# Decoder layer: latent attention, gated recurrent mixer, and mixture-of-experts feed-forward

A Trainium2 kernel in Tile, and a series of changes to it. Each change is traced through the code, then its result is given.

The kernel keeps the residual `xs` in SBUF, runs attention and the mixer in a first phase, then routes 256 tokens to 32 experts sorted by token count. Expert work is interleaved from two generators: `HEAVY` runs the dense expert, then the busiest ranks with hi/lo split weights, while `LIGHT` runs four ranks at a time in quarters of the partitions. Expert weights arrive by SP DMAs that keep code order, into nine `u8` slots (seven become a reused ring) and seven `u8b` slots. TensorE accumulates into eight PSUM banks, ScalarE and VectorE split weights and evacuate results, and the framework's tile dependencies order them. Tokens beyond a rank's capacity are handled by a final runtime loop over `n_spill`.

## The inputs

The reference program's inputs, by name, type and shape:

~~~text
x: float32 [1, 256, 2048]
c: float32 [1, 2048]
positions: int32 [1, 256]
w_ada: float32 [1, 2048, 12288]
b_ada: float32 [1, 12288]
norm_mix_g: float32 [1, 2048]
w_in: float32 [1, 2048, 9040]
q_a_norm_g: float32 [1, 512]
w_uq: float32 [1, 512, 1536]
kv_a_norm_g: float32 [1, 256]
w_ukv: float32 [1, 256, 2048]
q_norm_g: float32 [1, 192]
k_norm_g: float32 [1, 192]
conv_w: float32 [1, 4, 2048]
conv_b: float32 [1, 2048]
b_mlstm_gates: float32 [1, 2, 8]
mlstm_norm_g: float32 [1, 1024]
w_proj_a: float32 [1, 1024, 2048]
w_proj_b: float32 [1, 1024, 2048]
w_out: float32 [1, 2048, 2048]
norm_ffn_g: float32 [1, 2048]
w_group: float32 [1, 2048, 4]
b_group: float32 [1, 4]
w_router: float32 [1, 2048, 32]
b_router: float32 [1, 32]
w_gate_e: float32 [1, 32, 2048, 512]
w_up_e: float32 [1, 32, 2048, 512]
w_down_e: float32 [1, 32, 512, 2048]
~~~

## The kernel

This version passes the check below. Parts that the changes do not touch are left out, as marked.

~~~python
from contextlib import ExitStack
import numpy as np
import concourse.bass as bass
import concourse.tile as tile
from concourse import mybir
from concourse._compat import with_exitstack
F32 = mybir.dt.float32
F32R = mybir.dt.float32r
I32 = mybir.dt.int32
U32 = mybir.dt.uint32
AF = mybir.ActivationFunctionType
ALU = mybir.AluOpType
AX = mybir.AxisListType
PSUM = bass.MemoryType.PSUM
P = 128
T = 256
D = 2048
KT = D // P
H = 8
EPS = 1e-6
NE = 32
NEG = -1.0e30
HEAD_QK = 4
A2_BUFS = 40
B2 = 12
SKIP = [1, 1]
RING = 7
HTURN = [1, 3]
HEAVY_RATE = 1.5
AHEAD = 6
ADA_NUM, ADA_DEN = 3, 7
GATE_AHEAD = 4
HEAD_N = 7 + HEAD_QK
def _slots(*spec):
    out, n = {}, 0
    for name, w in spec:
        out[name] = slice(n, n + w)
        n += w
    return out, n
COLS, NCOLS = _slots(("b_ada", 96), ("mix_g", 16), ("qa_g", 4), ("kva_g", 2), ("qn_g", 1), ("qr_g", 1), ("kn_g", 1),
                     ("kr_g", 1), ("conv_w", 64), ("conv_b", 16), ("ml_g", 8), ("ffn_g", 16), ("gate_b", 16),
                     ("route_b", 36), ("inv", 1), ("cond", 16))
CONST, NCONST = _slots(("ident", 128), ("ones", 128), ("ustrict", 128), ("iota1", 128), ("giota", 32), ("eiota", 32),
                       ("ltmask", 32), ("static", 32), ("ecol", 1), ("scol", 1))
MASKS, NMASKS = _slots(("causal", 128), ("mask_st", 384), ("upper", 256), ("rot", 128), ("dup", 128), ("sel8", 64))
DENSE = 0
HEAVY = [("dense", 0), ("stack", 1, 1), ("stack", 2, 1)]
LIGHT = [("stack", r, 4) for r in (3, 7, 11, 15, 19, 23)]
LAST = ("stack", 27, 4)
@with_exitstack
def decoder_layer_kernel(ctx, tc, xT, c, pos, cols_d, const_d, mask_d, w_ada, w_head, w_half, w_blk, w_mlv, w_pa, w_pb, w_out,
                         w_uq, w_ukv, w_rt, w_gu, w_dn, outT):
    nc = tc.nc
    act, vec, pe, pool = nc.scalar, nc.vector, nc.tensor, nc.gpsimd
    ctx.enter_context(tc.manual_schedule(engines={mybir.EngineType.SP}))
    keep = ctx.enter_context(tc.tile_pool(name="keep", bufs=1))
    psum = ctx.enter_context(tc.tile_pool(name="psum", bufs=8, space=PSUM))
    big = ctx.enter_context(tc.tile_pool(name="big", bufs=9))
    w4 = ctx.enter_context(tc.tile_pool(name="w4", bufs=3))
    def bank(name):
        return psum.tile([P, 512], F32, name=name, tag="bank")
    def u8(name, dt=F32):
        return big.tile([P, 2048], dt, name=name, tag="u8")
    def flat(x):
        return x.rearrange("p a t -> p (a t)")
    def by2(x):
        return x.rearrange("p (a t) -> p a t", t=T)
    xs = keep.tile([P, KT, T], F32, name="xs")
    cols = keep.tile([P, NCOLS], F32, name="cols")
    const = keep.tile([P, NCONST], F32, name="const")
    mod = keep.tile([P, 96], F32, name="mod")
    gs = keep.tile([P, 2, KT], F32, name="gs")
    bada1 = keep.tile([P, 96], F32, name="bada1")
    epsc = keep.tile([P, 1], F32, name="epsc")
    rstd2 = keep.tile([P, T], F32, name="rstd2")
    lsb = keep.tile([36, T], F32, name="lsb")
    lcol = keep.tile([36, 1], F32, name="lcol")
    lg = keep.tile([P, 2, 40], F32, name="lg")
    def col(name, i=0, n=1, p0=0, p1=P):
        s = COLS[name].start + i
        return cols[p0:p1, s:s + n]
    def con(name, a=0, b=None, p1=P):
        s = CONST[name]
        return const[:p1, s.start + a:(s.stop if b is None else s.start + b)]
    ident, ones = con("ident"), con("ones")
    cond = u8("cond")
    nc.sync.dma_start(cond, c.to_broadcast([P, D]))
    nc.scalar.dma_start(cols, cols_d)
    nc.scalar.dma_start(const, const_d)
    act.activation(cond, cond, AF.Silu)
    for i in range(2):
        nc.sync.dma_start(xs[:, 8 * i:8 * i + 8], xT[:, 8 * i:8 * i + 8])
    vec.memset(epsc, EPS)
    pool.memset(lg, NEG)
    vec.tensor_scalar(bada1, col("b_ada", 0, 96), 1.0, None, op0=ALU.add)
    def ada(i):
        raw = u8("raw")
        nc.sync.dma_start(raw, w_ada[i])
        vec.scalar_tensor_tensor(raw, raw, 1.0, cond, op0=ALU.mult, op1=ALU.mult, accum_out=mod[:, i:i + 1])
    def ada_bias(a, b):
        vec.tensor_tensor(mod[:, a:b], mod[:, a:b], col("b_ada", a, b - a), op=ALU.add)
    def ada_gain(which, k0, k1, base, g):
        s = slice(base + k0, base + k1)
        if k1 - k0 == 1:
            vec.tensor_scalar(gs[:, which, k0:k1], mod[:, s], bada1[:, s], col(g, k0), op0=ALU.add, op1=ALU.mult)
        else:
            vec.tensor_tensor(gs[:, which, k0:k1], mod[:, s], bada1[:, s], op=ALU.add)
            vec.tensor_tensor(gs[:, which, k0:k1], gs[:, which, k0:k1], col(g, k0, k1 - k0), op=ALU.mult)
    def rsqrt(out, ssum, n):
        act.activation(out, ssum, AF.Ln, bias=epsc, scale=1.0 / n)
        act.activation(out, out, AF.Exp, scale=-0.5)
    phase_a = ExitStack()
    a1 = phase_a.enter_context(tc.tile_pool(name="a1", bufs=1))
    a2 = phase_a.enter_context(tc.tile_pool(name="a2", bufs=A2_BUFS))
    masks = a1.tile([P, NMASKS], F32, name="masks")
    nc.scalar.dma_start(masks, mask_d)
    def msk(name, a=0, b=None, p1=P):
        s = MASKS[name]
        return masks[:p1, s.start + a:(s.stop if b is None else s.start + b)]
    def t2(name, dt=F32):
        return a2.tile([P, 512], dt, name=name, tag="t2")
    def pair(name, dt=F32):
        return by2(t2(name, dt))
    def split(raw):
        n = raw.shape[-1]
        hi = w4.tile([P, 1024], F32R, name="whi", tag="whi")[:, :n]
        lo = w4.tile([P, 1024], F32R, name="wlo", tag="wlo")[:, :n]
        act.activation(hi, raw, AF.Copy)
        vec.tensor_tensor(lo, raw, hi.bitcast(F32), op=ALU.subtract)
        return hi, lo
    def split_act(src, name):
        hi, lo = pair(name + "h", F32R), pair(name + "l", F32R)
        act.activation(hi, src, AF.Copy)
        vec.tensor_tensor(lo, src, hi.bitcast(F32), op=ALU.subtract)
        return hi, lo
    def mm3(out, wh, wl, xh, xl, first, last):
        pe.matmul(out, wh, xh, start=first, stop=False)
        pe.matmul(out, wh, xl, start=False, stop=False)
        pe.matmul(out, wl, xh, start=False, stop=last)
# ... lines 140 to 152 left out
    def hhk(k):
        return hh[k // 8][:, k % 8]
    def hlk(k):
        return hl[k // 8][:, k % 8]
# ... lines 157 to 161 left out
    def step():
        while side:
            try:
                next(side[0])
                return
            except StopIteration:
                side.pop(0)
    def tick():
        ticks[0] += 1
        step()
        if headless[0] and rest_ada and (ticks[0] * ADA_NUM) // ADA_DEN > ((ticks[0] - 1) * ADA_NUM) // ADA_DEN:
            i = rest_ada.pop(0)
            ada(i)
            ada_done.get(i, lambda: None)()
    def emit():
        w, fn, after = pend.pop(0)
        fn(*w)
        if after:
            after()
        tick()
    def push(raw, fn, after=None):
        pend.append((split(raw), fn, after))
        if len(pend) > 1:
            emit()
    def flush():
        while pend:
            emit()
    def load(src):
        raw = u8("raw")
        nc.sync.dma_start(raw, src)
        return raw
    def push_block(raw, out, kt, xh, xl, after=None):
        for h in range(kt // 8):
            def fn(wh, wl, h=h):
                for k in range(8):
                    n = h * 8 + k
                    s = slice(k * P, (k + 1) * P)
                    mm3(out, wh[:, s], wl[:, s], xh(n), xl(n), n == 0, n == kt - 1)
            push(raw[:, h * 1024:(h + 1) * 1024], fn, after if h == kt // 8 - 1 else None)
    def evac(src, name, gain=None):
        t = t2(name)
        if gain:
            act.activation(t, src, AF.Identity, scale=col(gain))
        else:
            act.activation(t, src, AF.Copy)
        return by2(t)
    def square(src):
        t = t2("sq")
        act.activation(t, src, AF.Square)
        return by2(t)
# ... lines 212 to 214 left out
    def half_pair(src, half, after):
        raw = load(src[half])
        b = bank("hp")
        for i in range(2):
            push_block(raw[:, i * 1024:(i + 1) * 1024], b[:, i * T:(i + 1) * T], 8, lambda k: hhk(k + 8 * half),
                       lambda k: hlk(k + 8 * half), (lambda: after(b)) if i else None)
# ... lines 221 to 237 left out
    def keep_part(*keys):
        def after(bs):
            for key, b in zip(keys, bs if isinstance(bs, list) else [bs]):
                part[key] = t2("part")
                act.activation(part[key], b, AF.Copy)
        return after
    def add_part(*keys, then=None):
        def after(bs):
            for key, b in zip(keys, bs if isinstance(bs, list) else [bs]):
                vec.tensor_tensor(part[key], b, part[key], op=ALU.add)
            if then:
                then()
        return after
    def first_halves():
        for i in range(6):
            half_pair(w_half[i], 0, keep_part(("qk", i)))
            yield
        for nh in range(2):
            yield from v_half(nh, 0, keep_part(("v", nh, 0), ("v", nh, 1)))
        for i in range(4):
            half_pair(w_half[6 + i], 0, keep_part(("o", i)))
            yield
    trig = t2("trig")
    cs, sn = trig[:, :T], trig[:, T:]
    def rope_tables():
        pi = a2.tile([P, T], I32, name="pi", tag="t2")
# ... lines 264 to 301 left out
    def after_head():
        headless[0] = True
        side.extend([head_out(), lora_norm(), k_rope()])
    rope_tables()
    def conv_pair(i):
        for j in range(2):
            conv(HEAD_QK + 2 * i + j, part["qk", i][:, j * T:(j + 1) * T])
            yield
# ... lines 310 to 339 left out
    SC = 192.0 ** -0.5
    def sel(h):
        return con("ident", h, h + 1, p1=8).to_broadcast([8, P])
# ... lines 343 to 355 left out
    def q_rope(i):
        yield
        qr[i] = rope(qr[i], 2)
        yield
# ... lines 360 to 364 left out
                def fn(wh, wl, b=b):
                    for j in range(2):
                        for k in range(4):
                            s = slice(j * 512 + k * P, j * 512 + (k + 1) * P)
                            xh, xl = cn[k // 2]
                            mm3(b[:, j * T:(j + 1) * T], wh[:, s], wl[:, s], xh[:, k % 2], xl[:, k % 2], k == 0, k == 3)
# ... lines 371 to 391 left out
    rq = a1.tile([P, 2, 8], F32, name="rq")
    def qk_scale():
        rows = []
        for which in "qk":
            r = a2.tile([8, T], F32, name="rrow", tag="t2")
# ... lines 397 to 420 left out
            def fn(wh, wl, bs=bs):
                for i in range(4):
                    for k in range(2):
                        s = slice(i * 256 + k * P, i * 256 + (k + 1) * P)
                        mm3(bs[i // 2][:, (i % 2) * T:(i % 2 + 1) * T], wh[:, s], wl[:, s], xh[:, k], xl[:, k], k == 0, k == 1)
            def after(bs=bs, half=half):
                for i in range(2):
                    s = square(bs[i])
                    kn[2 * half + i] = evac(bs[i], "kn", "kn_g")
                    side.append(head_stat("k", 2 * half + i, s, kro[1]))
# ... lines 431 to 434 left out
            def fn(wh, wl, vb=vb):
                for k in range(2):
                    ns = slice(k * 512, k * 512 + 512)
                    for tt in range(2):
                        ts = slice(tt * P, (tt + 1) * P)
                        pe.matmul(vb[tt], xh[:, k, ts], wh[:, ns], start=k == 0, stop=False)
                        pe.matmul(vb[tt], xl[:, k, ts], wh[:, ns], start=False, stop=False)
                        pe.matmul(vb[tt], xh[:, k, ts], wl[:, ns], start=False, stop=k == 1)
            def after(vb=vb):
                row = []
                for tt in range(2):
                    v = t2("vv")
                    act.activation(v, vb[tt], AF.Copy)
                    row.append(v)
                vv.append(row)
            push(raw[:, nh * 1024:(nh + 1) * 1024], fn, after)
    def vslice(v, st, h):
        return v[h // 4][st][:, (h % 4) * P:(h % 4 + 1) * P]
    oT = [None] * 4
    def score(out, h, ts, ns):
        pr = h // 2
        pe.matmul(out, qn[pr][:, h % 2, ts], kn[pr][:, h % 2, ns], start=True, stop=False)
        pe.matmul(out, qr[pr // 2][:, pr % 2, ts], kr[pr][:, h % 2, ns], start=False, stop=True)
    def softmax(s, h0, nh, w, tt):
        sv = s.rearrange("p (h w) -> p h w", w=w)
        mx = a1.tile([P, 8], F32, name="mx", bufs=4)
# ... lines 461 to 511 left out
    def ml_v():
        for nh in range(2):
            def then(nh=nh):
                mlv[nh] = [part["v", nh, 0], part["v", nh, 1]]
            for _ in v_half(nh, 1, add_part(("v", nh, 0), ("v", nh, 1), then=then)):
                pass
    ml = {}
    def ml_gates():
        li = a1.tile([P, 2, 8], F32, name="li")
        lf = a1.tile([P, 6, 16], F32, name="lf")
# ... lines 522 to 558 left out
        acol = a1.tile([P, 2, 8], F32, name="acol")
        vec.tensor_tensor(acol, cb[:, 0:16].rearrange("p (a h) -> p a h", h=8), li, op=ALU.add)
        sc = [a2.tile([8, 384], F32, name=f"sc{i}", tag="t2") for i in range(2)]
# ... lines 562 to 568 left out
        m = a2.tile([8, 384], F32, name="mrow", tag="t2")
        vec.tensor_copy(m[:, 0:T], sc[i][:, P:])
        vec.tensor_copy(m[:, T:], sc[i][:, T:384])
        em = a2.tile([8, T], F32, name="em", tag="t2")
# ... lines 573 to 581 left out
    def ml_heads():
# ... lines 583 to 609 left out
        dn = a2.tile([8, T], F32, name="dn", tag="t2")
# ... lines 611 to 614 left out
        for pr in range(4):
# ... lines 616 to 629 left out
            for i in range(2):
                vec.scalar_tensor_tensor(hn[pr][:, i], hn[pr][:, i], col("ml_g", 2 * pr + i), r[:, i * T:(i + 1) * T],
                                         op0=ALU.mult, op1=ALU.mult)
            hm[pr] = split_act(hn[pr], "hm")
            yield
    def pick(lst, i):
        return lambda k: lst[k // 2][i][:, k % 2]
    def pair_gemm(srcs, name, after):
        b = bank(name)
        for i in range(2):
            push_block(load(srcs[i]), b[:, i * T:(i + 1) * T], KT, hhk, hlk, (lambda: after(b)) if i else None)
    def proj_gemm(src, x, after):
        raw = load(src)
        b = bank("pjb")
        for i in range(2):
            push_block(raw[:, i * 1024:(i + 1) * 1024], b[:, i * T:(i + 1) * T], 8, pick(x, 0), pick(x, 1),
                       (lambda: after(b)) if i else None)
    firsts, n_first = first_halves(), 0
    for k in range(KT):
        ada(16 + k)
        ada(k)
        raw = u8("raw")[:, :HEAD_N * P]
        nc.sync.dma_start(raw, w_head[k])
        ada_gain(0, k, k + 1, 16, "mix_g")
        ada_bias(k, k + 1)
        hp = t2("hp")
        vec.scalar_tensor_tensor(hp[:, :T], xs[:, k], gs[:, 0, k:k + 1], rstd[:, :T], op0=ALU.mult, op1=ALU.mult)
        act.activation(hhk(k), hp[:, :T], AF.Identity, bias=mod[:, k:k + 1])
        vec.scalar_tensor_tensor(hlk(k), hp[:, :T], mod[:, k:k + 1], hhk(k).bitcast(F32), op0=ALU.add, op1=ALU.subtract)
        for j0, j1 in ((0, 6), (6, HEAD_N)):
            def fn(wh, wl, j0=j0, j1=j1, k=k):
                for j in range(j0, j1):
                    s = slice((j - j0) * P, (j - j0 + 1) * P)
                    mm3(hblk[j], wh[:, s], wl[:, s], hhk(k), hlk(k), k == 0 and j % 2 == 0,
                        k == KT - 1 and (j % 2 == 1 or j == HEAD_N - 1))
# ... lines 665 to 668 left out
    for _ in firsts:
        pass
    for i in range(6):
        half_pair(w_half[i], 1, add_part(("qk", i), then=lambda i=i: side.append(conv_pair(i))))
        if i == 3:
            q_gemm()
# ... lines 675 to 677 left out
    def gate_out(pr):
        def then():
            so[pr] = part["o", pr]
            act.activation(so[pr], so[pr], AF.Sigmoid)
        return add_part(("o", pr), then=then)
# ... lines 683 to 685 left out
    side.append(ml_heads())
    mixed, gated, mxs = [None] * 8, [None] * 8, [None] * 8
    def gate(i):
        store, pr = (mixed, i) if i < 8 else (gated, i - 8)
        def after(b):
            store[pr] = t2("mx")
            act.activation(store[pr], b, AF.Sigmoid)
        pair_gemm([w_blk[2 * i + j] for j in range(2)], "ga", after)
    def proj(i):
        pr = i % 8
        src, w = (oT, w_pa) if i < 8 else (hm, w_pb)
        def after(b):
            t = mixed[pr] if i < 8 else gated[pr]
            vec.tensor_tensor(t, b, t, op=ALU.mult)
            if i >= 8:
                vec.tensor_tensor(t, t, mixed[pr], op=ALU.add)
                mxs[pr] = split_act(by2(t), "mx")
        if pr == 0:
            while src[3] is None:
                step()
        proj_gemm(w[pr], src, after)
    for i in range(16 + GATE_AHEAD):
        if i < 16:
            gate(i)
        if i >= GATE_AHEAD:
            proj(i - GATE_AHEAD)
    wr = a1.tile([P, KT * 36], F32, name="wr")
    nc.scalar.dma_start(wr, w_rt)
    accs = t2("accs")
    lb = bank("lb")
    last = {}
    ahead = []
    def prefetch():
        n = len(ahead)
        ahead.append(load(w_gu[DENSE, n] if n < 8 else w_dn[DENSE, n - 8]))
    def logit(n, xg):
        yield
        pe.matmul(lb[:36, :T + 1], wr[:, n * 36:(n + 1) * 36], xg[:, :T + 1], start=n == 0, stop=n == KT - 1)
    for n in range(KT):
        b = bank("wo")
        def after(b=b, n=n):
            vec.scalar_tensor_tensor(xs[:, n], b[:, :T], mod[:, 32 + n:33 + n], xs[:, n], op0=ALU.mult, op1=ALU.add)
            sq = t2("sq") if n else accs
            act.activation(sq[:, :T], xs[:, n], AF.Square)
            if 0 < n < KT - 1:
                pool.tensor_tensor(accs[:, :T], accs[:, :T], sq[:, :T], op=ALU.add)
            xg = t2("xg")
            vec.tensor_scalar(xg[:, :T], xs[:, n], gs[:, 1, n:n + 1], None, op0=ALU.mult)
            pool.tensor_copy(xg[:, T:T + 1], mod[:, 48 + n:49 + n])
            last[0] = sq
            side.append(logit(n, xg))
        push_block(load(w_out[n]), b[:, :T], KT, pick(mxs, 0), pick(mxs, 1), after)
        if n >= KT - 6:
            prefetch()
    while len(ahead) < AHEAD:
        prefetch()
    flush()
    while rest_ada:
        tick()
    sb2 = bank("ss2")
    pe.matmul(sb2[:, :T], ones, accs[:, :T], start=True, stop=False)
    pe.matmul(sb2[:, :T], ones, last[0][:, :T], start=False, stop=True)
    rsqrt(rstd2, sb2[:, :T], D)
    while side:
        step()
    act.activation(lcol, lb[:36, T:T + 1], AF.Copy)
    vec.tensor_tensor(lsb, lb[:36, :T], rstd2[:36], op=ALU.mult)
    vec.tensor_scalar(lsb, lsb, lcol, None, op0=ALU.add)
    phase_a.close()
    mo = ctx.enter_context(tc.tile_pool(name="mo", bufs=1, reuse_waits="tile"))
    big2 = ctx.enter_context(tc.tile_pool(name="big2", bufs=7, reuse_waits="tile"))
    b2 = ctx.enter_context(tc.tile_pool(name="b2", bufs=B2, reuse_waits="tile"))
    def s2(name, dt=F32):
        return b2.tile([P, 512], dt, name=name, tag="t2b")
    def v8(name, dt=F32):
        return big2.tile([P, 2048], dt, name=name, tag="u8b")
    turn = [0] + HTURN
    def fetch(src):
        turn[0] += 1
        raw = v8("rawb") if (turn[0] * turn[1]) // turn[2] > ((turn[0] - 1) * turn[1]) // turn[2] else u8("raw")
        nc.sync.dma_start(raw, src)
        return raw
    ring = []
    def fetch_used(src, cond):
        if len(ring) < RING:
            ring.append(u8("ring"))
            nc.sync.dma_start(ring[-1], src)
            return ring[-1]
        ring.append(ring.pop(0))
        nc.sync.dma_start(ring[-1], src, cond=cond)
        return ring[-1]
    def load_expert(e, w, ch, cond=None):
        if isinstance(e, int):
            n = ch + (0 if w is w_gu else 8)
            return ahead[n] if n < len(ahead) else fetch(w[e, ch])
        src = w[bass.ds(e, 1), ch].rearrange("a p k -> p (a k)")
        return fetch(src) if cond is None else fetch_used(src, cond)
    def small(name, shape, dt=F32):
        return mo.tile(shape, dt, name=name)
    gh = [v8("gh", F32R).rearrange("p (k t) -> p k t", t=T) for _ in range(2)]
    gl = [v8("gl", F32R).rearrange("p (k t) -> p k t", t=T) for _ in range(2)]
    h2r = [v8("h2r") for _ in range(2)]
    def ghk(k):
        return gh[k // 8][:, k % 8]
    def glk(k):
        return gl[k // 8][:, k % 8]
    def h2_tiles():
        for k in range(KT):
            hp = s2("hp")
            vec.scalar_tensor_tensor(hp[:, :T], xs[:, k], gs[:, 1, k:k + 1], rstd2, op0=ALU.mult, op1=ALU.mult)
            act.activation(hp[:, T:], hp[:, :T], AF.Identity, bias=mod[:, 48 + k:49 + k])
            act.activation(ghk(k), hp[:, :T], AF.Identity, bias=mod[:, 48 + k:49 + k])
            vec.tensor_tensor(glk(k), hp[:, T:], ghk(k).bitcast(F32), op=ALU.subtract)
            if k % 4 == 0:
# ... lines 800 to 807 left out
    R = {}
    def router():
# ... lines 810 to 834 left out
        A = small("A", [P, 2, 32])
        cb = small("cb", [P, 2, 32])
        for tt in range(2):
            for j in range(2):
# ... lines 839 to 844 left out
        for tt in range(2):
            pe.matmul(nb[:32, 32:33], A[:, tt], ones[:, 0:1], start=tt == 0, stop=tt == 1)
        cnt = small("cnt", [32, 33])
        rk = small("rk", [32, 64])
        rank = small("rank", [32, 1])
        perm = small("perm", [32, 32])
        vec.tensor_tensor(cnt[:, 0:32], nb[:32, 0:32], con("static", p1=32), op=ALU.add)
        vec.tensor_tensor(cnt[:, 32:33], nb[:32, 32:33], con("scol", p1=32), op=ALU.add)
        vec.scalar_tensor_tensor(rk[:, 0:32], cnt[:, 0:32], cnt[:, 32:33], con("ltmask", p1=32), op0=ALU.is_equal, op1=ALU.mult)
        vec.scalar_tensor_tensor(rk[:, 32:64], cnt[:, 0:32], cnt[:, 32:33], rk[:, 0:32], op0=ALU.is_gt, op1=ALU.add,
                                 accum_out=rank)
        vec.tensor_scalar(perm, con("eiota", p1=32), rank, None, op0=ALU.is_equal)
        yield
        ob = bank("ob")
        pe.matmul(ob[0:1, 0:32], con("ecol", p1=32), perm, start=True, stop=False)
        pe.matmul(ob[0:1, 32:64], cnt[:, 32:33], perm, start=False, stop=True)
        order = small("order", [1, 64], I32)
        vec.tensor_copy(order, ob[0:1, 0:64])
        R["order"] = order
        yield
        vec.tensor_scalar(sc[:, :, 0:1], m8[:, 0, :, 0:1], -1.0, None, op0=ALU.mult)
        for tt in range(2):
            act.activation(ex[:, tt], lg[:, tt, 0:8], AF.Exp, bias=sc[:, tt, 0:1], accum_out=sc[:, tt, 1:2])
        vec.reciprocal(sc[:, :, 1:2], sc[:, :, 1:2])
        vec.tensor_tensor(sc[:, :, 2:3], m8[:, 1, :, 1:2], m8[:, 1, :, 0:1], op=ALU.subtract)
        act.activation(sc[:, :, 3:4], sc[:, :, 2:3], AF.Exp)
        vec.tensor_scalar(sc[:, :, 4:5], sc[:, :, 3:4], 1.0, None, op0=ALU.add)
        vec.reciprocal(sc[:, :, 4:5], sc[:, :, 4:5])
        vec.tensor_tensor(sc[:, :, 5:6], sc[:, :, 1:2], sc[:, :, 4:5], op=ALU.mult)
        vec.tensor_tensor(sc[:, :, 6:7], sc[:, :, 5:6], sc[:, :, 3:4], op=ALU.mult)
        for tt in range(2):
            vec.tensor_scalar(cb[:, tt], oh[:, 0, tt], sc[:, tt, 5:6], None, op0=ALU.mult)
            vec.scalar_tensor_tensor(cb[:, tt], oh[:, 1, tt], sc[:, tt, 6:7], cb[:, tt], op0=ALU.mult, op1=ALU.add)
        pb = bank("pb")
        us = con("ustrict")
        pe.matmul(pb[:, 0:32], us, A[:, 0], start=True, stop=True)
        pe.matmul(pb[:, 32:64], ones, A[:, 0], start=True, stop=False)
        pe.matmul(pb[:, 32:64], us, A[:, 1], start=False, stop=True)
        qp = small("qp", [P, 2, 2, 32])
        vec.scalar_tensor_tensor(qp[:, 0], pb[:, 0:64].rearrange("p (a e) -> p a e", e=32), 1.0, A, op0=ALU.add, op1=ALU.mult)
        vec.tensor_copy(qp[:, 1], cb)
        yield
        qT = small("qT", [32, 2, T])
        qb = bank("qb")
        for j in range(2):
            for tt in range(2):
# ... lines 891 to 901 left out
        yield
        over = small("over", [32, 4])
        permo = small("permo", [32, 32])
        qo = small("qo", [32, T])
        cap = over[:, 0:1]
        vec.tensor_scalar(cap, rank, 3.0, 96.0, op0=ALU.is_lt, op1=ALU.mult)
        vec.tensor_scalar(over[:, 1:2], rank, 1.0, 128.0, op0=ALU.is_lt, op1=ALU.mult)
        vec.scalar_tensor_tensor(cap, cap, 32.0, over[:, 1:2], op0=ALU.add, op1=ALU.add)
        vec.tensor_tensor(over[:, 2:3], cnt[:, 32:33], cap, op=ALU.is_gt)
        vec.scalar_tensor_tensor(qo, qT[:, 0], cap, qT[:, 1], op0=ALU.is_gt, op1=ALU.mult)
        lb2 = bank("lb2")
        pe.matmul(lb2[:32, 64:65], con("ustrict", 0, 32, p1=32), over[:, 2:3], start=True, stop=True)
        vec.tensor_copy(over[:, 3:4], lb2[:32, 64:65])
        vec.tensor_scalar(permo, con("eiota", p1=32), over[:, 3:4], over[:, 2:3], op0=ALU.is_equal, op1=ALU.mult)
        lb3 = bank("lb3")
        pe.matmul(lb3[0:1, 0:32], con("ecol", p1=32), permo, start=True, stop=False)
        pe.matmul(lb3[0:1, 32:33], over[:, 2:3], ones[:32, 0:1], start=False, stop=True)
        spill = small("spill", [1, 33], I32)
        vec.tensor_copy(spill, lb3[0:1, 0:33])
        R.update(spill=spill, permo=permo, qo=qo)
        yield
    reg = {}
    def expert(r):
        if r not in reg:
            reg[r] = nc.sync.value_load(R["order"][0:1, r:r + 1], min_val=0, max_val=NE - 1)
        return reg[r]
    routed = {}
    def used(r):
        if r not in routed:
            routed[r] = nc.sync.value_load(R["order"][0:1, 32 + r:33 + r], min_val=0, max_val=2 * T) != 0
        return routed[r]
    def accumulate(d, src):
        vec.scalar_tensor_tensor(xs[:, d], src, mod[:, 80 + d:81 + d], xs[:, d], op0=ALU.mult, op1=ALU.add)
    def halves(raw):
        return [split(raw[:, i * 1024:(i + 1) * 1024]) for i in range(2)]
    def ahead1(gen):
        prev = None
        for item in gen:
            if prev is not None:
                yield prev
            prev = item
        yield prev
    def dense(e, sel_w, weights, gh, gl):
        ghk, glk = [lambda k, g=g: g[k // 8][:, k % 8] for g in (gh, gl)]
        gb = [bank("gu") for _ in range(4)]
        def gu():
            for ch in range(8):
                raw = load_expert(e(), w_gu, ch)
                for a in range(2):
                    yield 2 * ch + a, split(raw[:, a * 1024:(a + 1) * 1024])
        for k, (wh, wl) in ahead1(gu()):
            for f in range(4):
                for u in range(2):
                    s = slice(u * 512 + f * P, u * 512 + (f + 1) * P)
                    mm3(gb[f][:, u * T:(u + 1) * T], wh[:, s], wl[:, s], ghk(k), glk(k), k == 0 and u == 0,
                        k == KT - 1 and u == 1)
            yield 0.5
        cw = bank("cw")
        pe.matmul(cw[:, :T], sel_w(), weights(), start=True, stop=True)
        wt = s2("wt")
        act.activation(wt[:, :T], cw[:, :T], AF.Copy)
        at = []
        for f2 in range(2):
            t = s2("at")
            for j in range(2):
                dst = t[:, j * T:(j + 1) * T]
                g = gb[2 * f2 + j]
                act.activation(dst, g[:, :T], AF.Silu)
                vec.tensor_tensor(dst, g[:, T:], dst, op=ALU.mult)
                vec.tensor_tensor(dst, dst, wt[:, :T], op=ALU.mult)
            th, tl = s2("ath", F32R), s2("atl", F32R)
            act.activation(th, t, AF.Copy)
            vec.tensor_tensor(tl, t, th.bitcast(F32), op=ALU.subtract)
            at.append((th, tl))
        yield "act"
        def dn():
            for ch in range(4):
                raw = load_expert(e(), w_dn, ch)
                for a in range(2):
                    yield 2 * ch + a, split(raw[:, a * 1024:(a + 1) * 1024])
        for n, (wh, wl) in ahead1(dn()):
            if n % 2 == 0:
                bs = [bank("dd") for _ in range(2)]
            for d in range(4):
                o = bs[d // 2][:, (d % 2) * T:(d % 2 + 1) * T]
                for j in range(2):
                    f = (n % 2) * 2 + j
                    s = slice(j * 512 + d * P, j * 512 + (d + 1) * P)
                    fs = slice(j * T, (j + 1) * T)
                    mm3(o, wh[:, s], wl[:, s], at[n % 2][0][:, fs], at[n % 2][1][:, fs], f == 0 and d % 2 == 0,
                        f == 3 and d % 2 == 1)
            if n % 2:
                for d in range(4):
                    accumulate(2 * (n - 1) + d, bs[d // 2][:, (d % 2) * T:(d % 2 + 1) * T])
            yield 0.5
    def prep(r0, E, heavy):
        C = P // E
        qs = R["qs"]
        G = s2("G")
        gt = [G[:, tt * P:(tt + 1) * P] for tt in range(2)]
        gw = [G[:, T + tt * P:T + (tt + 1) * P] for tt in range(2)]
        for tt in range(2):
            g3 = gt[tt].rearrange("p (e s) -> p e s", e=E)
            vec.tensor_tensor(g3, qs[:, 0, tt, r0:r0 + E, None].to_broadcast([P, E, C]),
                              con("iota1", 0, C)[:, None, :].to_broadcast([P, E, C]), op=ALU.is_equal)
            vec.tensor_tensor(gw[tt].rearrange("p (e s) -> p e s", e=E), g3,
                              qs[:, 1, tt, r0:r0 + E, None].to_broadcast([P, E, C]), op=ALU.mult)
        cb = bank("cb")
        for tt in range(2):
            pe.transpose(cb[:, tt * P:(tt + 1) * P], gw[tt], ident)
        gT = s2("gT", F32R)
        wc = mo.tile([P, 1], F32, name="wc", bufs=3)
        vec.tensor_reduce(wc, cb[:, :T], axis=AX.X, op=ALU.add)
        vec.tensor_scalar(gT[:, :T], cb[:, :T], 0.0, None, op0=ALU.is_gt)
        xg = [(v8 if heavy else u8)("xg")] if E > 1 else [v8("xh", F32R), v8("xl", F32R)]
        for q in range(4):
            b = bank("xb")
            for i in range(4):
                k = 4 * q + i
                for tt in range(2):
                    pe.matmul(b[:, i * P:(i + 1) * P], h2r[tt][:, k * P:(k + 1) * P], gt[tt], start=tt == 0, stop=tt == 1)
            s = slice(q * 512, (q + 1) * 512)
            act.activation(xg[0][:, s], b, AF.Copy)
            if E == 1:
                vec.tensor_tensor(xg[1][:, s], b, xg[0][:, s].bitcast(F32), op=ALU.subtract)
        return xg, gT, wc
    def mm_wide(out, xh, xl, wh, wl, first, last):
        pe.matmul(out, xh, wh, start=first, stop=False)
        pe.matmul(out, xl, wh, start=False, stop=False)
        pe.matmul(out, xh, wl, start=False, stop=last)
    pre = {}
    def stack(r0, E):
        C = P // E
        xg, gT, wc = pre[r0]
        es = [(expert(r0 + j), used(r0 + j) if E > 1 else None) for j in range(E)]
        gu = [bank("gu") for _ in range(2)]
        def gu_chunks():
            for ch in range(8):
                raws = [load_expert(e, w_gu, ch, n) for e, n in es]
                for a in range(2):
                    yield 2 * ch + a, ([split(raws[0][:, a * 1024:(a + 1) * 1024])] if E == 1 else
                                       [r[:, a * 1024:(a + 1) * 1024] for r in raws])
        for k, ws in ahead1(gu_chunks()) if E == 1 else gu_chunks():
            for u in range(2):
                us = slice(u * 512, (u + 1) * 512)
                if E == 1:
                    ks = slice(k * P, (k + 1) * P)
                    mm_wide(gu[u], xg[0][:, ks], xg[1][:, ks], ws[0][0][:, us], ws[0][1][:, us], k == 0, k == KT - 1)
                else:
                    for j in range(E):
                        pe.matmul(gu[u][j * C:(j + 1) * C, :], xg[0][:, k * P + j * C:k * P + (j + 1) * C], ws[j][:, us],
                                  start=k == 0, stop=k == KT - 1)
            yield 0.5 * E
        s = s2("s")
        act.activation(s, gu[0], AF.Silu)
# ... lines 1057 to 1065 left out
        def dn_chunks():
            for ch in range(4):
                raws = [load_expert(e, w_dn, ch, n) for e, n in es]
                yield ch, ([halves(raws[0])] if E == 1 else raws)
        def finish(ch, yb):
            yh, yl = s2("yh", F32R), s2("yl", F32R)
            act.activation(yh, yb, AF.Copy)
            vec.tensor_tensor(yl, yb, yh.bitcast(F32), op=ALU.subtract)
            return ch, yh, yl
# ... lines 1075 to 1084 left out
        done = None
        for ch, ws in dn_chunks():
            yb = bank("yb")
            for f in range(4):
                fs = slice(f * P, (f + 1) * P)
                if E == 1:
                    wh, wl = ws[0][f // 2]
                    o = slice((f % 2) * 512, (f % 2 + 1) * 512)
                    mm_wide(yb, aT[0][:, fs], aT[1][:, fs], wh[:, o], wl[:, o], f == 0, f == 3)
                else:
                    for j in range(E):
                        pe.matmul(yb[j * C:(j + 1) * C, :], aT[0][:, f * P + j * C:f * P + (j + 1) * C],
                                  ws[j][:, f * 512:(f + 1) * 512], start=f == 0, stop=f == 3)
            if done:
                combine(*done)
            done = finish(ch, yb)
            yield E
        combine(*done)
    route, tiles = router(), h2_tiles()
    first = dense(lambda: DENSE, lambda: con("ident", DENSE, DENSE + 1, p1=32).to_broadcast([32, P]),
                  lambda: R["qT"][:, 1], gh, gl)
    started = 0.0
    for i in range(max(KT, 8)):
        next(route, None)
        if i < KT:
            next(tiles)
        if i in (0, 1, 2):
            started += next(first)
    def unit(u):
        if u[0] == "dense":
            r = u[1]
            return dense(lambda: expert(r), lambda: R["perm"][:, r:r + 1].to_broadcast([32, P]), lambda: R["qT"][:, 1], gh, gl)
        return stack(u[1], u[2])
    def stream(units, gen=None):
        heavy = gen is not None
        ready = lambda u: u[0] == "dense" or u[1] in pre
        for i in range(-1 if gen else 0, len(units)):
            if i >= 0:
                if not ready(units[i]):
                    pre[units[i][1]] = prep(*units[i][1:], heavy)
                gen = unit(units[i])
            for what in gen:
                if what != "act":
                    yield what
                else:
                    if i + 1 < len(units) and not ready(units[i + 1]):
                        pre[units[i + 1][1]] = prep(*units[i + 1][1:], heavy)
                    yield "act"
    heavy, light = stream(HEAVY, first), stream(LIGHT)
    n_heavy, n_light = 12.0 * (1 + sum(u[2] if len(u) > 2 else 1 for u in HEAVY)) * HEAVY_RATE, 12.0 * sum(u[2] for u in LIGHT)
    streams, total, done = [heavy, light], (n_heavy, n_light), [started, 0.0]
    forced = []
    while any(streams):
        i = forced.pop(0) if forced else int(done[0] / total[0] > done[1] / total[1])
        if not streams[i]:
            i = 1 - i
        got = next(streams[i], None)
        if got == "act":
            forced = [1 - i] * SKIP[i]
        elif got:
            done[i] += got
        else:
            streams[i] = None
    with tc.If(nc.values_load(R["order"][0:1, 32 + LAST[1]:33 + LAST[1]], min_val=0, max_val=2 * T) != 0):
        for _ in stream([LAST]):
            pass
    n_spill = nc.values_load(R["spill"][0:1, 32:33], min_val=0, max_val=NE - 1)
    with tc.For_i(0, n_spill, 1) as i:
        e = nc.sync.value_load(R["spill"][0:1, bass.ds(i, 1)], min_val=0, max_val=NE - 1)
        which = mo.tile([32, P], F32, name="which")
        vec.tensor_copy(which, R["permo"][:, bass.ds(i, 1)].to_broadcast([32, P]))
        xh = [v8("gh", F32R).rearrange("p (k t) -> p k t", t=T) for _ in range(2)]
        xl = [v8("gl", F32R).rearrange("p (k t) -> p k t", t=T) for _ in range(2)]
        for k in range(KT):
            tb = bank("tb")
            for tt in range(2):
                pe.transpose(tb[:, tt * P:(tt + 1) * P], h2r[tt][:, k * P:(k + 1) * P], ident)
            act.activation(xh[k // 8][:, k % 8], tb[:, :T], AF.Copy)
            vec.tensor_tensor(xl[k // 8][:, k % 8], tb[:, :T], xh[k // 8][:, k % 8].bitcast(F32), op=ALU.subtract)
        for _ in dense(lambda: e, lambda: which, lambda: R["qo"], xh, xl):
            pass
    for i in range(4):
        nc.sync.dma_start(outT[:, 4 * i:4 * i + 4], xs[:, 4 * i:4 * i + 4])
_TWO_PI = 2.0 * np.pi
C1 = 6.28125
C2 = float(np.float32(np.floor((_TWO_PI - C1) * 2.0 ** 21) / 2.0 ** 21))
C3 = float(np.float32(_TWO_PI - C1 - C2))
def _constants():
    k = np.zeros((P, NCONST), np.float32)
    m = np.zeros((P, NMASKS), np.float32)
    def put(name, a):
        a = np.asarray(a, np.float32)
        dst, where = (k, CONST) if name in CONST else (m, MASKS)
        dst[:a.shape[0], where[name]] = a
# ... lines 1179 to 1194 left out
    put("sel8", np.tile(np.eye(8).reshape(1, 64), (P, 1)))
    put("iota1", np.tile(i + 1, (P, 1)))
    e = np.arange(NE)
    put("giota", np.tile(e // 8, (P, 1)))
    put("eiota", np.tile(e, (P, 1)))
    put("ltmask", e[None, :] < e[:, None])
    st = np.where(e == DENSE, -1.0e6, 0.0)
    put("static", np.tile(st, (NE, 1)))
# ... lines 1203 to 1205 left out
def _layout(v):
    f = lambda n: np.asarray(v[n])
    pk = lambda w: np.ascontiguousarray(w.reshape(-1, P, w.shape[-1]).transpose(1, 0, 2))
    vc = lambda a: a.reshape(-1, P).T
    def blocks(w, nb=1):
        k, n = w.shape
        a = w.reshape(k // P, P, n // (P * nb), nb, P).transpose(2, 1, 3, 0, 4)
        return np.ascontiguousarray(a).reshape(n // (P * nb), P, -1)
# ... lines 1214 to 1219 left out
    two = np.concatenate([mqk[:, P * HEAD_QK:], mlo], 1)
    half = np.stack([blocks(two[:D // 2], 2), blocks(two[D // 2:], 2)], 1)
    blk = np.concatenate([blocks(ga), blocks(gb)], 0)
    mlv = mlv.reshape(4, 4, P, 2, 512).transpose(3, 0, 2, 1, 4).reshape(2, 4, P, 2048)
    uq = f("w_uq")[0].reshape(512, H, 192)
    uq = np.concatenate([uq[:, :, :P].reshape(512, 1024), uq[:, :, P:].reshape(512, 512)], 1)
    ukv = f("w_ukv")[0].reshape(256, H, 256)
    uk, uv = ukv[:, :, :P].reshape(256, 1024), ukv[:, :, P:].reshape(256, 1024)
    uv = uv.reshape(2, P, 2, 512).transpose(1, 2, 0, 3).reshape(P, 2048)
# ... lines 1229 to 1235 left out
    def put(name, a):
        cols[:, COLS[name]] = a
# ... lines 1238 to 1252 left out
    put("inv", np.tile(inv, 4)[:, None])
# ... lines 1254 to 1274 left out
def kernel(**inputs):
# ... lines 1276 to 1279 left out
    for name, a in _layout(inputs).items():
        a = np.ascontiguousarray(a)
        arrays[f"in_{name}_dram"] = a
        args.append(nc.dram_tensor(f"in_{name}_dram", a.shape, mybir.dt.from_np(a.dtype), kind="ExternalInput").ap())
    args.append(nc.dram_tensor("out_0_dram", (P, KT, T), F32, kind="ExternalOutput").ap())
# ... lines 1285 to 1290 left out
~~~

## The check

Each version is built for the chip and then run in the instruction-level simulator with its race detector on. The run must end, and the outputs must be finite and agree with the reference within bounds. A version can fail by a data race (a PSUM bank conflict among them), a semaphore race, a deadlock, NaN or inf, wrong values, a read of memory that it has not written, or a refusal by the build. The simulator fills memory that was never written with NaN and refuses most reads of bytes that still belong to an earlier tile. Tile gives a tile its slot at its first write; tiles of one tag take their slots in the order in which the code first writes them, while other ready work may be reordered; a deadlock over slots is found when the kernel is built.

## Change 1, to the kernel above

~~~diff
--- before.py
+++ after.py
@@ -26,7 +26,6 @@
 SKIP = [1, 1]
 RING = 7
 HTURN = [1, 3]
-HEAVY_RATE = 1.5
 AHEAD = 6
 ADA_NUM, ADA_DEN = 3, 7
 GATE_AHEAD = 4
@@ -45,11 +44,10 @@
 MASKS, NMASKS = _slots(("causal", 128), ("mask_st", 384), ("upper", 256), ("rot", 128), ("dup", 128), ("sel8", 64))
 DENSE = 0
 HEAVY = [("dense", 0), ("stack", 1, 1), ("stack", 2, 1)]
-LIGHT = [("stack", r, 4) for r in (3, 7, 11, 15, 19, 23)]
-LAST = ("stack", 27, 4)
+LIGHT = [("stack", r, 4) for r in range(3, 31, 4)]
 @with_exitstack
 def decoder_layer_kernel(ctx, tc, xT, c, pos, cols_d, const_d, mask_d, w_ada, w_head, w_half, w_blk, w_mlv, w_pa, w_pb, w_out,
-                         w_uq, w_ukv, w_rt, w_gu, w_dn, outT):
+                         w_uq, w_ukv, w_rt, w_gu, w_dn, outT, probe=lambda *a: None):
     nc = tc.nc
     act, vec, pe, pool = nc.scalar, nc.vector, nc.tensor, nc.gpsimd
     ctx.enter_context(tc.manual_schedule(engines={mybir.EngineType.SP}))
@@ -875,6 +873,7 @@
         for tt in range(2):
             vec.tensor_scalar(cb[:, tt], oh[:, 0, tt], sc[:, tt, 5:6], None, op0=ALU.mult)
             vec.scalar_tensor_tensor(cb[:, tt], oh[:, 1, tt], sc[:, tt, 6:7], cb[:, tt], op0=ALU.mult, op1=ALU.add)
+        probe("comb", cb)
         pb = bank("pb")
         us = con("ustrict")
         pe.matmul(pb[:, 0:32], us, A[:, 0], start=True, stop=True)
@@ -919,6 +918,7 @@
         spill = small("spill", [1, 33], I32)
         vec.tensor_copy(spill, lb3[0:1, 0:33])
         R.update(spill=spill, permo=permo, qo=qo)
+        probe("over", over); probe("cnt", cnt); probe("rank", rank)
         yield
     reg = {}
     def expert(r):
@@ -994,7 +994,7 @@
                 for d in range(4):
                     accumulate(2 * (n - 1) + d, bs[d // 2][:, (d % 2) * T:(d % 2 + 1) * T])
             yield 0.5
-    def prep(r0, E, heavy):
+    def prep(r0, E):
         C = P // E
         qs = R["qs"]
         G = s2("G")
@@ -1013,7 +1013,7 @@
         wc = mo.tile([P, 1], F32, name="wc", bufs=3)
         vec.tensor_reduce(wc, cb[:, :T], axis=AX.X, op=ALU.add)
         vec.tensor_scalar(gT[:, :T], cb[:, :T], 0.0, None, op0=ALU.is_gt)
-        xg = [(v8 if heavy else u8)("xg")] if E > 1 else [v8("xh", F32R), v8("xl", F32R)]
+        xg = [u8("xg")] if E > 1 else [v8("xh", F32R), v8("xl", F32R)]
         for q in range(4):
             b = bank("xb")
             for i in range(4):
@@ -1110,28 +1110,28 @@
             next(tiles)
         if i in (0, 1, 2):
             started += next(first)
+    probe("h2T", *gh)
     def unit(u):
         if u[0] == "dense":
             r = u[1]
             return dense(lambda: expert(r), lambda: R["perm"][:, r:r + 1].to_broadcast([32, P]), lambda: R["qT"][:, 1], gh, gl)
         return stack(u[1], u[2])
     def stream(units, gen=None):
-        heavy = gen is not None
         ready = lambda u: u[0] == "dense" or u[1] in pre
         for i in range(-1 if gen else 0, len(units)):
             if i >= 0:
                 if not ready(units[i]):
-                    pre[units[i][1]] = prep(*units[i][1:], heavy)
+                    pre[units[i][1]] = prep(*units[i][1:])
                 gen = unit(units[i])
             for what in gen:
                 if what != "act":
                     yield what
                 else:
                     if i + 1 < len(units) and not ready(units[i + 1]):
-                        pre[units[i + 1][1]] = prep(*units[i + 1][1:], heavy)
+                        pre[units[i + 1][1]] = prep(*units[i + 1][1:])
                     yield "act"
     heavy, light = stream(HEAVY, first), stream(LIGHT)
-    n_heavy, n_light = 12.0 * (1 + sum(u[2] if len(u) > 2 else 1 for u in HEAVY)) * HEAVY_RATE, 12.0 * sum(u[2] for u in LIGHT)
+    n_heavy, n_light = 12.0 * (1 + len(HEAVY)), 12.0 * sum(u[2] for u in LIGHT)
     streams, total, done = [heavy, light], (n_heavy, n_light), [started, 0.0]
     forced = []
     while any(streams):
@@ -1145,9 +1145,6 @@
             done[i] += got
         else:
             streams[i] = None
-    with tc.If(nc.values_load(R["order"][0:1, 32 + LAST[1]:33 + LAST[1]], min_val=0, max_val=2 * T) != 0):
-        for _ in stream([LAST]):
-            pass
     n_spill = nc.values_load(R["spill"][0:1, 32:33], min_val=0, max_val=NE - 1)
     with tc.For_i(0, n_spill, 1) as i:
         e = nc.sync.value_load(R["spill"][0:1, bass.ds(i, 1)], min_val=0, max_val=NE - 1)
~~~

The change folds `LAST` into `LIGHT` and drops its `tc.If`, removes `HEAVY_RATE` and `prep`'s `heavy` argument so that `xg` comes from `u8`, and adds a no-op `probe` with calls. Two things are to be checked: whether every `u8` and `v8` slot in the new interleaving is released by work not queued behind its waiter, and whether ranks 27 to 30 compute correctly when their experts are unused.

In the kernel above, the stacks in `HEAVY` have `E` of 1, while `LIGHT` and `LAST` run with `gen=None`. So `(v8 if heavy else u8)` already chose `u8` for every `E > 1`. Of `big`'s nine slots the ring keeps seven, leaving two for `xg` and `raw`. Early ring tiles wait on `ahead` chunks, which are already loaded and are freed by `split` on ScalarE and VectorE. A later `raw` is freed by its own `split`, and an old `xg` by sixteen `k` steps whose ring DMAs precede the next `prep`. In `big2` the seventh slot serves `rawb`; `xh` and `xl` come after the last gate-up that reads `gh` and `gl`. Every release rests on DMAs issued earlier on SP.

The first `RING` fetches carry no `cond`, so all seven ring tiles hold finite weights. For an unused rank the later DMAs are skipped and those weights stay. Its column of `A` sums to zero, so `qp` is zero there, while `iota1` starts at 1. Hence its parts of `gt`, `gw`, `xg` and `wc` are zero, and ranks 27 to 30 add nothing when unused.

Verdict: it passes the check.

Result: the version passed the check.

## Change 2, on top of change 1

~~~diff
--- before.py
+++ after.py
@@ -707,6 +707,9 @@
             gate(i)
         if i >= GATE_AHEAD:
             proj(i - GATE_AHEAD)
+    probe("qn", *qn); probe("qr", *qr); probe("kn", *kn); probe("kr", *kr)
+    probe("oTh", *[o[0] for o in oT]); probe("oTl", *[o[1] for o in oT])
+    probe("qk", *qk)
     wr = a1.tile([P, KT * 36], F32, name="wr")
     nc.scalar.dma_start(wr, w_rt)
     accs = t2("accs")
@@ -749,6 +752,9 @@
     act.activation(lcol, lb[:36, T:T + 1], AF.Copy)
     vec.tensor_tensor(lsb, lb[:36, :T], rstd2[:36], op=ALU.mult)
     vec.tensor_scalar(lsb, lsb, lcol, None, op0=ALU.add)
+    probe("hmh", *[o[0] for o in hm]); probe("hml", *[o[1] for o in hm])
+    probe("mxh", *[o[0] for o in mxs]); probe("mxl", *[o[1] for o in mxs])
+    probe("mod", mod); probe("x1", xs)
     phase_a.close()
     mo = ctx.enter_context(tc.tile_pool(name="mo", bufs=1, reuse_waits="tile"))
     big2 = ctx.enter_context(tc.tile_pool(name="big2", bufs=7, reuse_waits="tile"))
@@ -918,7 +924,6 @@
         spill = small("spill", [1, 33], I32)
         vec.tensor_copy(spill, lb3[0:1, 0:33])
         R.update(spill=spill, permo=permo, qo=qo)
-        probe("over", over); probe("cnt", cnt); probe("rank", rank)
         yield
     reg = {}
     def expert(r):
@@ -1041,7 +1046,7 @@
                 for a in range(2):
                     yield 2 * ch + a, ([split(raws[0][:, a * 1024:(a + 1) * 1024])] if E == 1 else
                                        [r[:, a * 1024:(a + 1) * 1024] for r in raws])
-        for k, ws in ahead1(gu_chunks()) if E == 1 else gu_chunks():
+        for k, ws in ahead1(gu_chunks()):
             for u in range(2):
                 us = slice(u * 512, (u + 1) * 512)
                 if E == 1:
~~~

The change adds `probe` calls, drops three in `router`, and runs `gu_chunks()` through `ahead1` for every `E` in `stack`. Two things are to be checked: whether every name and list entry passed to `probe` is bound where the call stands, and whether each `ring` tile still holds the chunk its `raws` entry names when the matmuls of both halves read it.

`probe` defaults to `lambda *a: None`, so adding or dropping a call emits nothing. The starred lists are only unpacked; `qk` is bound in lines left out. The indexed ones have been consumed already: `pick` has indexed all four `oT` entries through `proj` before the first group, and all of `hm` and `mxs` by the `flush()` before the second. This place holds.

For `E` of 4, `gu_chunks` yields plain views of the ring tiles, with no `split` copy. Each chunk takes four ring tiles of `RING = 7`. `ahead1` yields each item but the last only after pulling the next one, so item `2 * ch + 1` comes out after chunk `ch + 1` has called `fetch_used` four times. Two chunks need eight tiles. The fourth call pops the oldest tile, which is chunk `ch`'s `raws[0]`, and writes rank `r0 + 3`'s chunk `ch + 1` into it.

The matmuls for `j` of 0 come later in the code, so the dependency orders them after that DMA. Whenever rank `r0 + 3` is used, odd `k` from 1 to 13 multiply rank `r0`'s tokens by another expert's weights. No race arises; the sums are simply wrong.

Verdict: it gives wrong values.

Result: the version gave wrong values.

~~~text
output 0 (1, 256, 2048): relative error 1.883e-01 (under 2e-2 is asked for); farthest at (0, 238, 1169): -0.20368000864982605 for -64.47926330566406
~~~

## Change 3, on top of change 1

This one passes the check and is taken as given; later changes start from it.

~~~diff
--- before.py
+++ after.py
@@ -707,6 +707,9 @@
             gate(i)
         if i >= GATE_AHEAD:
             proj(i - GATE_AHEAD)
+    probe("qn", *qn); probe("qr", *qr); probe("kn", *kn); probe("kr", *kr)
+    probe("oTh", *[o[0] for o in oT]); probe("oTl", *[o[1] for o in oT])
+    probe("qk", *qk)
     wr = a1.tile([P, KT * 36], F32, name="wr")
     nc.scalar.dma_start(wr, w_rt)
     accs = t2("accs")
@@ -749,6 +752,9 @@
     act.activation(lcol, lb[:36, T:T + 1], AF.Copy)
     vec.tensor_tensor(lsb, lb[:36, :T], rstd2[:36], op=ALU.mult)
     vec.tensor_scalar(lsb, lsb, lcol, None, op0=ALU.add)
+    probe("hmh", *[o[0] for o in hm]); probe("hml", *[o[1] for o in hm])
+    probe("mxh", *[o[0] for o in mxs]); probe("mxl", *[o[1] for o in mxs])
+    probe("mod", mod); probe("x1", xs)
     phase_a.close()
     mo = ctx.enter_context(tc.tile_pool(name="mo", bufs=1, reuse_waits="tile"))
     big2 = ctx.enter_context(tc.tile_pool(name="big2", bufs=7, reuse_waits="tile"))
@@ -918,7 +924,6 @@
         spill = small("spill", [1, 33], I32)
         vec.tensor_copy(spill, lb3[0:1, 0:33])
         R.update(spill=spill, permo=permo, qo=qo)
-        probe("over", over); probe("cnt", cnt); probe("rank", rank)
         yield
     reg = {}
     def expert(r):
~~~

## Change 4, on top of change 3

~~~diff
--- before.py
+++ after.py
@@ -924,6 +924,7 @@
         spill = small("spill", [1, 33], I32)
         vec.tensor_copy(spill, lb3[0:1, 0:33])
         R.update(spill=spill, permo=permo, qo=qo)
+        probe("over", over); probe("cnt", cnt); probe("rank", rank)
         yield
     reg = {}
     def expert(r):
@@ -1018,7 +1019,7 @@
         wc = mo.tile([P, 1], F32, name="wc", bufs=3)
         vec.tensor_reduce(wc, cb[:, :T], axis=AX.X, op=ALU.add)
         vec.tensor_scalar(gT[:, :T], cb[:, :T], 0.0, None, op0=ALU.is_gt)
-        xg = [u8("xg")] if E > 1 else [v8("xh", F32R), v8("xl", F32R)]
+        xg = [(v8 if heavy else u8)("xg")] if E > 1 else [v8("xh", F32R), v8("xl", F32R)]
         for q in range(4):
             b = bank("xb")
             for i in range(4):
~~~

The change restores the `probe` calls for `over`, `cnt` and `rank`, and lets `prep` choose `v8` or `u8` for a stacked `xg` by `heavy`. Two things are to be checked: whether `heavy` as `prep` sees it selects the intended pool, and whether each `big2` slot awaited by `xg`, `rawb`, `xh` or `xl` is released by work not queued behind that wait.

In the version this one starts from, `prep(r0, E)` neither takes nor assigns `heavy`. The name resolves to the enclosing `heavy, light = stream(HEAVY, first), stream(LIGHT)`, a generator object, which is always true. The light stacks, the only ones with `E > 1`, therefore take `xg` from `v8`.

`big2` has seven slots. `gh`, `gl` and `h2r` hold six and an `xg` the seventh. `ahead` covers six chunks, so the opening dense expert fetches gate-up chunks 6 and 7 as turns 1 and 2 from `u8`, and its first down chunk as turn 3 from `v8("rawb")`. Then `done[0]` is 8 of 48, level with 56 of 336. Stack 3 accounts for 48, so ranks 7 to 10 are inside gate-up and their `xg` is live.

SP keeps code order, so nothing behind `rawb`'s DMA can issue on SP. That `xg` is freed only after ring chunks queued behind it. `gh` and `gl` await `("dense", 0)`, whose weights are also behind; `h2r` is read by later `prep` calls and the spill loop. All seven holders depend on the waiter, and the circle closes.

Verdict: it deadlocks.

Result: the version deadlocked.

~~~text
DeadlockException: Deadlock detected!
Tile rawb_9115 (needed by I-9116, InstDMACopy from kernel.py::770) is waiting for a slot of tag 'u8b' of pool 'big2' (bufs=7); all of that tag's slots are held by gh_7757, gh_7758, gl_7759, gl_7760, h2r_7761, h2r_7762, xg_8591.
If the tiles on a line above must be live at the same time, raise bufs= for their tag or give some of them another tag.
  line 1288, in kernel: with tile.TileContext(nc) as tc:
~~~
